# A change to a kernel

A Trainium2 kernel in Tile. Each change is traced through the code before it is run; then its result is given, and at the end why.

## The inputs

From the reference program:

~~~python
D_MODEL = 1024
BATCH = 1
SEQ = 1024
DEPTH = 1
N_HEADS_MLA = 8
QK_NOPE_DIM = 64
QK_ROPE_DIM = 32
V_HEAD_DIM = 64
Q_LORA_RANK = 384
KV_LORA_RANK = 256
D_MLA = N_HEADS_MLA * V_HEAD_DIM
N_CONV_GROUPS = 4
CONV_GROUP_DIM = 64
D_CONV = N_CONV_GROUPS * CONV_GROUP_DIM
CONV_WIDTH = 3
N_FOURIER_GROUPS = 4
FOURIER_GROUP_DIM = 64
D_FOURIER = N_FOURIER_GROUPS * FOURIER_GROUP_DIM
D_MIX = D_MLA + D_CONV + D_FOURIER
IN_SPLITS = (Q_LORA_RANK, KV_LORA_RANK, QK_ROPE_DIM, D_CONV, D_CONV, D_CONV, D_FOURIER)
D_IN = sum(IN_SPLITS)
N_EXPERT_GROUPS = 4
EXPERTS_PER_GROUP = 8
TOP_K_IN_GROUP = 2
D_EXPERT = 256
Q_BLOCK = 128
ROPE_THETA = 10000.0
LN_EPS = 1e-5
RMS_EPS = 1e-6
DEEPNORM_ALPHA = (2.0 * DEPTH) ** 0.25
DEEPNORM_BETA = (8.0 * DEPTH) ** -0.25
kernel_name = 'hybrid_mla_conv_fourier_hmoe_deepnorm_encoder'
_drawn_inputs = setup_inputs
def setup_inputs(seed: int = 0) -> dict:
    key = jax.random.key(seed)
    ks = jax.random.split(key, 24)
    f32 = jnp.float32
    L = DEPTH
    def nrm(k, shape, scale):
        return jax.random.normal(k, shape, f32) * scale
    return {
        'x': nrm(ks[0], (BATCH, SEQ, D_MODEL), 1.0),
        'ln_in_g': 1.0 + nrm(ks[1], (D_MODEL,), 0.02),
        'ln_in_b': nrm(ks[2], (D_MODEL,), 0.02),
        'w_in': nrm(ks[3], (L, D_MODEL, D_IN), D_MODEL ** -0.5),
        'g_q': 1.0 + nrm(ks[4], (L, Q_LORA_RANK), 0.02),
        'g_kv': 1.0 + nrm(ks[5], (L, KV_LORA_RANK), 0.02),
        'w_uq': nrm(ks[6], (L, Q_LORA_RANK, N_HEADS_MLA, QK_NOPE_DIM + QK_ROPE_DIM), Q_LORA_RANK ** -0.5),
        'w_ukv': nrm(ks[7], (L, KV_LORA_RANK, N_HEADS_MLA, QK_NOPE_DIM + V_HEAD_DIM), KV_LORA_RANK ** -0.5),
        'w_conv': nrm(ks[8], (L, CONV_WIDTH, D_CONV), CONV_WIDTH ** -0.5),
        'w_out': nrm(ks[9], (L, D_MIX, D_MODEL), DEEPNORM_BETA * D_MIX ** -0.5),
        'ln1_g': 1.0 + nrm(ks[10], (L, D_MODEL), 0.02),
        'ln1_b': nrm(ks[11], (L, D_MODEL), 0.02),
        'w_group': nrm(ks[12], (L, D_MODEL, N_EXPERT_GROUPS), D_MODEL ** -0.5),
        'b_group': nrm(ks[13], (L, N_EXPERT_GROUPS), 0.01),
        'w_router': nrm(ks[14], (L, D_MODEL, N_EXPERT_GROUPS, EXPERTS_PER_GROUP), D_MODEL ** -0.5),
        'b_router': nrm(ks[15], (L, N_EXPERT_GROUPS, EXPERTS_PER_GROUP), 0.01),
        'w_gate': nrm(ks[16], (L, N_EXPERT_GROUPS, EXPERTS_PER_GROUP, D_MODEL, D_EXPERT), D_MODEL ** -0.5),
        'w_up': nrm(ks[17], (L, N_EXPERT_GROUPS, EXPERTS_PER_GROUP, D_MODEL, D_EXPERT), D_MODEL ** -0.5),
        'w_down': nrm(ks[18], (L, N_EXPERT_GROUPS, EXPERTS_PER_GROUP, D_EXPERT, D_MODEL), DEEPNORM_BETA * D_EXPERT ** -0.5),
        'ln2_g': 1.0 + nrm(ks[19], (L, D_MODEL), 0.02),
        'ln2_b': nrm(ks[20], (L, D_MODEL), 0.02),
    }
def setup_inputs(seed=0):
    import zlib
    import numpy as np
    out = dict(_drawn_inputs(seed))
    spreads = {}
    factors = {'g_q': 8.0,
     'g_kv': 8.0,
     'b_group': 23.43,
     'b_router': 23.319,
     'ln2_g': 8.057,
     'ln2_b': 8.361}
    for name, (base, spread) in spreads.items():
        noise = np.random.default_rng([zlib.crc32(name.encode()), seed]).standard_normal(out[name].shape)
        drawn = base * np.exp(spread * noise) if base else spread * noise
        out[name] = jnp.asarray(drawn.astype(out[name].dtype))
    for name, factor in factors.items():
        out[name] = (out[name] * factor).astype(out[name].dtype)
    return out
~~~

## The kernel

This version passes the check below. Parts that the changes do not touch are left out, as marked.

~~~python
import numpy as np
from concourse import bass, mybir
F32 = mybir.dt.float32
F32R = mybir.dt.float32r
BF16 = mybir.dt.bfloat16
I32 = mybir.dt.int32
U32 = mybir.dt.uint32
AF = mybir.ActivationFunctionType
ALU = mybir.AluOpType
AX = mybir.AxisListType
PSUM = bass.MemoryType.PSUM
DRAM = bass.MemoryType.DRAM
P = 128
NTOK = 1024
D = 1024
NT = NTOK // P
KD = D // P
H = 8
QR = 384
KVR = 256
NE = 32
BLK = P
NOV = 15
EMPTY = 4096.0
ALPHA = 2.0 ** 0.25
SCALE = 96 ** -0.5
LN_EPS = 1e-5
RMS_EPS = 1e-6
RF = 4
NF = NTOK // RF
LEAD = 4
HOLD = 2
GA = 6
def constants():
# ... lines 35 to 39 left out
    c["ropec"] = np.ascontiguousarray(np.tile(np.concatenate([cos, cos], 0), (4, 1)).astype(np.float32))
    c["ropes"] = np.ascontiguousarray(np.tile(np.concatenate([-sin, sin], 0), (4, 1)).astype(np.float32))
    b = np.arange(NF).reshape(2, P)
    k2 = np.arange(NF)
    ft = np.zeros((RF, P, 2, 2, NF))
    for k1 in range(RF):
        for be in range(2):
            m = (b[be][:, None] * (k1 + RF * k2)[None, :]) % NTOK
            ph = 2 * np.pi * m / NTOK
            ft[k1, :, be, 0] = np.cos(ph)
            ft[k1, :, be, 1] = -np.sin(ph)
    c["ft"] = ft.astype(np.float32).reshape(RF, P, 4 * NF)
    i = np.arange(64)
    th = 2 * np.pi * ((i[:, None] * i[None, :]) % 64) / 64
# ... lines 54 to 69 left out
def layout(i):
# ... lines 71 to 73 left out
    bc = 672
    order = [w[:, 384:512], w[:, 512:640], w[:, 0:128], w[:, 128:256], w[:, 256:384], w[:, 1440:1568], w[:, 1568:1696]]
    for j in range(2):
        for s in (1, 2, 0):
            lo = bc + 256 * s + 128 * j
            order.append(w[:, lo:lo + 128])
    z["wt"] = np.stack([t.reshape(KD, P, P).transpose(1, 0, 2).reshape(P, KD * P) for t in order])
    wpe = np.concatenate([w[:, 640:672], w[:, 656:672], w[:, 640:656]], 1)
    z["wpe"] = wpe.reshape(KD, P, 64).transpose(1, 0, 2).reshape(P, KD * 64)
    def col(v):
        return v.reshape(-1, P).T
# ... lines 85 to 89 left out
    def wqt(cols):
        return cols.reshape(3, P, P).transpose(1, 0, 2).reshape(P, 3 * P)
    qt = [wqt(wq[:, 2 * hp:2 * hp + 2, :64].reshape(QR, P)) for hp in range(4)]
    qt += [wqt(wq[:, 4 * j:4 * j + 4, 64:].reshape(QR, P)) for j in range(2)]
    z["wq"] = np.stack(qt)
# ... lines 95 to 107 left out
def build(tc, nc, A, dbg=None, stop=None):
    import contextlib
    V, S, G, T = nc.vector, nc.scalar, nc.gpsimd, nc.tensor
    ctx = contextlib.ExitStack()
    cp = ctx.enter_context(tc.tile_pool(name="cp", bufs=1))
    tp = ctx.enter_context(tc.tile_pool(name="tp", bufs=1))
    sp = ctx.enter_context(tc.tile_pool(name="sp", bufs=2))
    dp = ctx.enter_context(tc.tile_pool(name="dp", bufs=1, space=DRAM))
    pp = ctx.enter_context(tc.tile_pool(name="pp", bufs=1, space=PSUM))
    SLOTS = {"W": 7, "H": 16, "L": 10, "O": 8, "M": 6}
    def dump(name, ap):
        if dbg and name in dbg:
            nc.sync.dma_start(A[name], ap)
    def f32(ap):
        return ap.bitcast(F32)
    def big(tag, name, dt=F32, shape=(P, 1024)):
        return tp.tile(list(shape), dt, name=name, tag=tag, bufs=SLOTS[tag])
    def acc(name="acc"):
        return pp.tile([P, 1024], F32, name=name, tag="acc", bufs=3)
    def sm(name="sm"):
        return pp.tile([P, 512], F32, name=name, tag="sm", bufs=2)
    def s2(name, shape=(P, 512)):
        return sp.tile(list(shape), F32, name=name, tag="s2", bufs=4)
    def qtile(name, dt=F32):
        return sp.tile([P, 512], dt, name=name, bufs=1)
    def split(src, hi, lo):
        S.activation(hi, src, AF.Copy)
        V.tensor_sub(lo, src, f32(hi))
    def mm3(out, lh, ll, rh, rl, start, stop):
        T.matmul(out, lh, rh, start=start, stop=False)
        T.matmul(out, lh, rl, start=False, stop=False)
        T.matmul(out, ll, rh, start=False, stop=stop)
    def half(i):
        return slice(512 * i, 512 * i + 512)
    def tok(t):
        return slice(t * P, (t + 1) * P)
    ident = cp.tile([P, P], F32, name="ident")
    nc.scalar.dma_start(ident, A["ident"])
    vec = cp.tile([P, 43], F32, name="vec")
# ... lines 147 to 150 left out
    eps = cp.tile([P, 2], F32, name="eps")
    V.memset(eps[:, 0:1], LN_EPS)
    V.memset(eps[:, 1:2], RMS_EPS)
    ones = cp.tile([P, P], F32, name="ones")
    V.memset(ones, 1.0)
    bd = big("L", "bd", F32, (P, 2 * P))
    negi = cp.tile([NT, NT], F32, name="negi")
    ah_d = dp.tile([NTOK, D], F32, name="ah_d")
    h1_d = dp.tile([NTOK, D], F32, name="h1_d")
    y_d = dp.tile([2 * NTOK, D], F32, name="y_d")
    def stats(src):
        st = sp.tile([P, 2, 6], F32, name="st", bufs=4)
        for j in range(2):
            V.bn_stats(st[:, j], src[:, half(j)])
        mv = sp.tile([P, 2], F32, name="mv", bufs=4)
        V.bn_aggr(mv, st)
        rs = sp.tile([P, 1], F32, name="rs", bufs=4)
        S.activation(rs, mv[:, 1:2], AF.Sqrt, bias=eps[:, 0:1])
        V.reciprocal(rs, rs)
        return mv[:, 0:1], rs
    hh = [big("H", f"hh{k}", F32R) for k in range(KD)]
# ... lines 172 to 174 left out
    def load_w(j):
        n = 512 if j == "pe" else 1024
        raw = big("W", "wr", F32, (P, n))
        nc.sync.dma_start(raw, A["wpe"] if j == "pe" else A["wt"][j])
        wts[j] = [raw, n]
    def split_w(j):
        raw, n = wts[j]
        wh, wl = big("W", "wh", F32R, (P, n)), big("W", "wl", F32R, (P, n))
        split(raw, wh, wl)
        wts[j] = (wh, wl)
# ... lines 185 to 197 left out
    def ln_tile(t):
        mu, rs = stats(xt[t])
        if t % 2 == 0:
            V.tensor_scalar(xt[t], xt[t], mu, rs, op0=ALU.subtract, op1=ALU.mult)
        else:
            nb = sp.tile([P, 1], F32, name="nb")
            V.tensor_scalar(nb, mu, rs, -1.0, op0=ALU.mult, op1=ALU.mult)
            S.activation(xt[t], xt[t], AF.Identity, bias=nb, scale=rs)
    def scaled_residual(t):
        al = big("M", "al")
        G.tensor_tensor(al, xt[t], ag, ALU.mult)
        G.tensor_tensor(al, al, ab, ALU.add)
        nc.sync.dma_start(ah_d[tok(t)], al)
    def transp(hf_, k):
        ps = sm("tr")
        for j in range(4):
            T.transpose(ps[:, tok(j)], xt[4 * hf_ + j][:, tok(k)], ident)
        h = s2("hf")
        S.activation(h, ps, AF.Identity, bias=lnb[:, k:k + 1], scale=lng[:, k:k + 1])
        V.tensor_copy(hh[k][:, half(hf_)], h)
        V.tensor_sub(hl[k][:, half(hf_)], h, f32(hh[k][:, half(hf_)]))
    IP = {}
    def inproj_half(j, i):
        wh, wl = wts[j]
        m = 64 if j == "pe" else P
        if j not in IP:
            IP[j] = acc("ip")
        for k in range(KD):
            mm3(IP[j][:m, half(i)], wh[:, k * m:(k + 1) * m], wl[:, k * m:(k + 1) * m], hh[k][:, half(i)],
                hl[k][:, half(i)], k == 0, k == KD - 1)
    def inproj(j):
        for i in range(2):
            inproj_half(j, i)
        return IP[j]
# ... lines 232 to 244 left out
    for k in range(KD):
        transp(1, k)
    S.activation(ag, ag, AF.Copy, scale=ALPHA)
    S.activation(ab, ab, AF.Copy, scale=ALPHA)
    for t in range(NT):
        scaled_residual(t)
# ... lines 251 to 253 left out
    load_w(1)
    oT = [None] * 8
    fu = []
    def fourier_in(ct, ps):
        fT = big("L", "fT")
        S.activation(fT, ps, AF.Copy)
        av = [big("L", "fa", F32, (P, 4, 256)) for _ in range(2)]
        for t in range(8):
            ps = sm("fc")
            T.matmul(ps[:, :256], fT[:, tok(t)], bd, start=True, stop=True)
            S.activation(av[t // 4][:, t % 4], ps[:, :256], AF.Copy)
        return av
    def butterfly(av):
        x02, x13 = (av[0][:, 0:2], av[1][:, 0:2]), (av[0][:, 2:4], av[1][:, 2:4])
        pm = [big("L", "fp", F32, (P, 2, 2, 256)) for _ in range(2)]
        p_, m_ = pm[0][:, 0], pm[0][:, 1]
        pp_, mm_ = pm[1][:, 0], pm[1][:, 1]
        G.tensor_tensor(p_, x02[0], x02[1], ALU.add)
        G.tensor_tensor(pp_, x13[0], x13[1], ALU.add)
        G.tensor_tensor(m_, x02[0], x02[1], ALU.subtract)
        G.tensor_tensor(mm_, x13[0], x13[1], ALU.subtract)
        u = [big("M", "fu", F32, (P, 2, 2, 256)) for _ in range(2)]
        us = [u[0][:, 0], u[0][:, 1], u[1][:, 0], u[1][:, 1]]
        G.tensor_tensor(us[0], p_, pp_, ALU.add)
        G.tensor_tensor(us[2], p_, pp_, ALU.subtract)
        G.tensor_tensor(us[1][:, :, 0:128], m_[:, :, 0:128], mm_[:, :, 128:256], ALU.subtract)
        G.tensor_tensor(us[1][:, :, 128:256], m_[:, :, 128:256], mm_[:, :, 0:128], ALU.add)
        G.tensor_tensor(us[3][:, :, 0:128], m_[:, :, 0:128], mm_[:, :, 128:256], ALU.add)
        G.tensor_tensor(us[3][:, :, 128:256], m_[:, :, 128:256], mm_[:, :, 0:128], ALU.subtract)
        fu.append(us)
    ft = {}
    def load_ft(k1):
        ft[k1] = big("W", "ftab", F32, (P, 2, 2, NF))
        nc.sync.dma_start(ft[k1].rearrange("p a b n -> p (a b n)"), A["ft"][k1])
    def fourier_out(k1):
        for ct in range(2):
            if oT[6 + ct] is None:
                oT[6 + ct] = big("O", "oF")
            ov = oT[6 + ct].rearrange("p (k r) -> p r k", r=RF)
            ps = sm("fy")
            n = 0
            for be in range(2):
                for ri in range(2):
                    T.matmul(ps[:, :NF], fu[ct][k1][:, be, 128 * ri:128 * ri + 128], ft[k1][:, be, ri], start=n == 0,
                             stop=n == 3)
                    n += 1
            S.activation(ov[:, k1], ps[:, :NF], AF.Copy)
    fa0 = fourier_in(0, IP[5])
    inproj_half(0, 0)
    fa1 = fourier_in(1, IP[6])
    inproj_half(0, 1)
    split_w(1)
    load_w(2)
    class Latent:
        def __init__(self, n):
            self.n, self.cf, self.sq = n, [], None
        def add(self, ps):
            c = big("O", "cf")
            V.tensor_copy(c, ps)
            s = big("O", "sq")
            S.activation(s, ps, AF.Square)
            if self.sq is not None:
                G.tensor_tensor(s, s, self.sq, ALU.add)
            self.sq = s
            self.cf.append(c)
        def norm(self):
            self.rst = big("O", "rst")
            for i in range(2):
                ps = sm("ms")
                T.matmul(ps, ones, self.sq[:, half(i)], start=True, stop=True)
                S.activation(self.rst[:, half(i)], ps, AF.Sqrt, bias=eps[:, 1:2], scale=1.0 / self.n)
                V.reciprocal(self.rst[:, half(i)], self.rst[:, half(i)])
        def done(self):
            out = []
            for c in self.cf:
                V.tensor_mul(c, c, self.rst)
                ch, cl = big("L", "ch", F32R), big("L", "cl", F32R)
                split(c, ch, cl)
                out.append((ch, cl))
            return out
# ... lines 334 to 355 left out
    ropek = [big("O", "ropek", F32, (32, 1024)) for _ in range(2)]
    nc.sync.dma_start(ropek[0], A["ropec"][0:32])
    nc.sync.dma_start(ropek[1], A["ropes"][0:32])
    inproj("pe")
    lq.norm()
# ... lines 361 to 363 left out
    V.tensor_add(kr, kr, k2)
    S.activation(kr, kr, AF.Copy, scale=SCALE)
    krs = big("O", "krs")
    krh, krl = krs[0:32], krs[32:64]
    S.activation(krh.bitcast(F32R), kr, AF.Copy)
    V.tensor_sub(krl, kr, krh)
    split_w(7)
# ... lines 371 to 373 left out
    cvs[0] = big("O", "cs")
    S.activation(cvs[0], IP[7], AF.Copy)
    cq = lq.done()
    split_w(8)
    load_w(9)
    def conv_mid(j, ps):
        up = big("O", "up")
        V.tensor_mul(up, ps, cvs[j])
        y = big("O", "oC")
        V.tensor_scalar(y, up, wconv[:, 3 * j + 1:3 * j + 2], None, op0=ALU.mult)
        V.scalar_tensor_tensor(y[:, 1:], up[:, :NTOK - 1], wconv[:, 3 * j:3 * j + 1], y[:, 1:], op0=ALU.mult, op1=ALU.add)
        V.scalar_tensor_tensor(y[:, :NTOK - 1], up[:, 1:], wconv[:, 3 * j + 2:3 * j + 3], y[:, :NTOK - 1],
                               op0=ALU.mult, op1=ALU.add)
        oT[4 + j] = y
    inproj(8)
    conv_mid(0, IP[8])
    split_w(9)
    load_w(10)
    inproj(9)
    V.tensor_mul(oT[4], IP[9], oT[4])
    split_w(10)
    load_w(11)
    inproj(10)
    cvs[1] = big("O", "cs")
    S.activation(cvs[1], IP[10], AF.Copy)
    split_w(11)
    load_w(12)
# ... lines 401 to 403 left out
    def load_kv(name, tag):
        raw = big("W", name + "r")
        nc.sync.dma_start(raw, A[name])
        rv = raw.rearrange("p (a k c) -> p a k c", k=2, c=P if name == "wk" else 512)
        for k in range(2):
            G.tensor_scalar(rv[:, :, k], rv[:, :, k], gkv[:, k:k + 1], 0.0, op0=ALU.mult, op1=ALU.add)
        h_, l_ = big(tag, name + "h", F32R), big(tag, name + "l", F32R)
        split(raw, h_, l_)
        return h_, l_
    wvh, wvl = load_kv("wv", "W")
    wkh, wkl = load_kv("wk", "M")
    inproj(12)
    V.tensor_mul(oT[5], IP[12], oT[5])
    for n, (ch, cl) in enumerate(ckv + cq):
        dump(f"cn{n}", f32(ch))
# ... lines 419 to 421 left out
    for s in range(2):
        d = {n: big("H", f"{n}{s}", F32R) for n in ("QO", "QOl", "KO", "KOl")}
        d.update(dE)
        sets.append(d)
    vv = [big("H", "v", F32, (P, 2, 512)) for _ in range(4)]
    def const_rows(d, e, zero, one, pe, eng=None):
        eng = eng or G
        for n in ("K" + e, "K" + e + "l", "Q" + e + "l"):
            eng.memset(f32(d[n][zero]), 0.0)
        eng.memset(f32(d["K" + e][one]), 1.0)
        V.tensor_copy(d["K" + e][pe], krh)
        V.tensor_copy(d["K" + e + "l"][pe], krl)
    def qw(j):
        raw = qtile("wqr")[:, :3 * P]
        nc.sync.dma_start(raw, A["wq"][j])
        for k in range(3):
            G.tensor_scalar(raw[:, tok(k)], raw[:, tok(k)], gq[:, k:k + 1], 0.0, op0=ALU.mult, op1=ALU.add)
        wh, wl = qtile("wqh", F32R)[:, :3 * P], qtile("wql", F32R)[:, :3 * P]
        split(raw, wh, wl)
        return wh, wl
    def qproj(w):
        ps = acc("qp")
        for i in range(2):
            for k in range(3):
                mm3(ps[:, half(i)], w[0][:, tok(k)], w[1][:, tok(k)], cq[k][0][:, half(i)], cq[k][1][:, half(i)],
                    k == 0, k == 2)
        return ps
    def qnope(hp, ps):
        d = sets[hp % 2]
        S.activation(d["QE"][0:64], ps[0:64], AF.Copy)
        V.tensor_sub(d["QEl"][0:64], ps[0:64], f32(d["QE"][0:64]))
        S.activation(d["QO"][64:128], ps[64:128], AF.Copy)
        V.tensor_sub(d["QOl"][64:128], ps[64:128], f32(d["QO"][64:128]))
    pes = []
    swap = [(i + 16) % 32 for i in range(32)]
    ropes = {}
    def qpe(ps):
        r1, r2 = big("W", "r1"), big("W", "r2")
        V.tensor_mul(r1, ps, ropes["c"])
        V.stream_shuffle(r2, ps, swap)
        V.tensor_mul(r2, r2, ropes["s"])
        G.tensor_tensor(r1, r1, r2, ALU.add)
        rh, rl = big("M", "rh", F32R), big("M", "rl", F32R)
        split(r1, rh, rl)
        pes.append((rh, rl))
    def place_pe(hp):
        d = sets[hp % 2]
        rh, rl = pes[hp // 2]
        b = 64 * (hp % 2)
        S.activation(d["QE"][64:96], f32(rh[b:b + 32]), AF.Copy)
        V.tensor_copy(d["QEl"][64:96], f32(rl[b:b + 32]))
        S.activation(d["QO"][0:32], f32(rh[b + 32:b + 64]), AF.Copy)
        V.tensor_copy(d["QOl"][0:32], f32(rl[b + 32:b + 64]))
    def kproj(hp):
        ps = acc("kp")
        for i in range(2):
            for k in range(2):
                ks = slice(hp * 256 + k * P, hp * 256 + (k + 1) * P)
                mm3(ps[:, half(i)], wkh[:, ks], wkl[:, ks], ckv[k][0][:, half(i)], ckv[k][1][:, half(i)], k == 0, k == 1)
        return ps
    def knope(hp, ps):
        d = sets[hp % 2]
        for n, r in (("KE", slice(0, 64)), ("KO", slice(64, 128))):
            S.activation(d[n][r], ps[r], AF.Copy, scale=SCALE)
            V.scalar_tensor_tensor(d[n + "l"][r], ps[r], SCALE, f32(d[n][r]), op0=ALU.mult, op1=ALU.subtract)
    def rows(h):
        if h % 2 == 0:
            return slice(0, 104), slice(96, 128), slice(96, 104)
        return slice(0, 128), slice(32, 64), slice(32, 40)
    def operands(h):
        d = sets[(h // 2) % 2]
        e = "E" if h % 2 == 0 else "O"
        return d["Q" + e], d["Q" + e + "l"], d["K" + e], d["K" + e + "l"]
    mxs = {}
    def max_tile(h, t):
        q, _, k, _ = operands(h)
        r, z, m = rows(h)
        if t == 0:
            G.memset(f32(q[z]), 0.0)
            mxs[h] = sp.tile([P, NT], F32, name="mx")
        ps = acc("mp")
        for i in range(2):
            T.matmul(ps[:, half(i)], q[r, tok(t)], k[r, half(i)], start=True, stop=True)
        V.tensor_reduce(mxs[h][:, t:t + 1], ps, AX.X, ALU.max)
    def max_rows(h):
        q = operands(h)[0]
        m = rows(h)[2]
        ps = sm("mt")
        T.transpose(ps[0:NT, 0:P], mxs[h], ident)
        V.tensor_tensor(q[m].rearrange("r (t j) -> r t j", t=NT),
                        negi[:, :, None].to_broadcast([NT, NT, P]),
                        ps[0:NT, None, 0:P].to_broadcast([NT, NT, P]), ALU.mult)
    def vproj(t):
        ps = sm("vp")
        for k in range(2):
            mm3(ps, ckv[k][0][:, tok(t)], ckv[k][1][:, tok(t)], wvh[:, half(k)], wvl[:, half(k)], k == 0, k == 1)
        S.activation(vv[t // 2][:, t % 2], ps, AF.Copy)
    pvs, prob, ssums = {}, {}, {}
    def score(h, t):
        q, ql, k, kl = operands(h)
        r = rows(h)[0]
        ps = acc("sc")
        for i in range(2):
            mm3(ps[:, half(i)], k[r, tok(t)], kl[r, tok(t)], q[r, half(i)], ql[r, half(i)], True, True)
        p = big("W", "p")
        S.activation(p, ps, AF.Exp)
        prob[h, t] = p
        if t == 1:
            ssums[h] = big("W", "ssum")
            G.tensor_tensor(ssums[h], prob[h, 0], p, ALU.add)
        elif t > 1:
            G.tensor_tensor(ssums[h], ssums[h], p, ALU.add)
    def pv(h, t):
        if t == 0:
            pvs[h] = sm("pv")
        p = prob.pop((h, t))
        for i in range(2):
            T.matmul(pvs[h][64 * i:64 * i + 64], vv[t // 2][:, t % 2, 64 * h:64 * h + 64], p[:, half(i)],
                     start=t == 0, stop=t == NT - 1)
    def finish(h):
        dn = sm("dn")
        for i in range(2):
            T.matmul(dn[64 * i:64 * i + 64], ones[:, 0:64], ssums[h][:, half(i)], start=True, stop=True)
        rec = s2("rec")
        V.reciprocal(rec, dn)
        if h % 2 == 0:
            oT[h // 2] = big("O", "oM")
        o = oT[h // 2][64 * (h % 2):64 * (h % 2) + 64]
        for i in range(2):
            hs = slice(64 * i, 64 * i + 64)
            V.tensor_mul(o[:, half(i)], pvs[h][hs], rec[hs])
    w0 = qw(0)
    w1 = qw(4)
    ropes["c"], ropes["s"] = big("W", "ropec"), big("W", "ropes")
    nc.sync.dma_start(ropes["c"], A["ropec"])
    nc.sync.dma_start(ropes["s"], A["ropes"])
    ps = qproj(w0)
    const_rows(sets[0], "E", slice(96, 128), slice(96, 104), slice(64, 96))
    qnope(0, ps)
    ps = kproj(0)
    knope(0, ps)
    ps = qproj(w1)
    qpe(ps)
    const_rows(sets[0], "O", slice(32, 64), slice(32, 40), slice(0, 32))
    w2 = qw(5)
    place_pe(0)
    for t in range(4):
        vproj(t)
    load_ft(0)
    load_ft(1)
    ps = qproj(w2)
    for t in range(4, 8):
        vproj(t)
    for t in range(4):
        max_tile(0, t)
    qpe(ps)
    for k1 in range(RF):
        if k1 >= 2:
            load_ft(k1)
        fourier_out(k1)
        max_tile(0, k1 + 4)
    const_rows(sets[1], "O", slice(32, 64), slice(32, 40), slice(0, 32))
    max_rows(0)
    woh, wol, wraw = [None] * KD, [None] * KD, [None] * KD
    def load_wo(m):
        wraw[m] = big("M", "wor")
        nc.sync.dma_start(wraw[m], A["wo"][m])
    def split_wo(m):
        woh[m], wol[m] = big("H", f"woh{m}", F32R), big("H", f"wol{m}", F32R)
        split(wraw[m], woh[m], wol[m])
    for h in range(H):
        if h == 6:
            for m in range(6):
                load_wo(m)
        nxt = h + 1
        odd = h % 2 == 1 and nxt < H
        hp = nxt // 2
        if odd:
            wn = qw(hp)
        for t in range(NT):
            score(h, t)
            if odd and t == 0:
                qnope(hp, qproj(wn))
            if odd and t == 1:
                knope(hp, kproj(hp))
                place_pe(hp)
            if nxt < H:
                lo = 3 if odd else 0
                for u in range(NT):
                    if min(6, lo + (u if not odd else u // 2)) == t:
                        max_tile(nxt, u)
                if t == 6:
                    max_rows(nxt)
            if t == 0 and h > 0:
                pv(h - 1, 6)
                pv(h - 1, 7)
            if t == 1 and h > 0:
                finish(h - 1)
            if t >= 2 and t % 2 == 0:
                pv(h, t - 2)
                pv(h, t - 1)
            if h == 6 and t in (3, 6):
                split_wo(t // 3 - 1)
            if h == 7 and t in (3, 6):
                split_wo(t // 3 + 1)
    pv(H - 1, 6)
    pv(H - 1, 7)
    finish(H - 1)
    for k in range(8):
        dump(f"oT{k}", oT[k])
    if stop == "1B":
        ctx.close()
        return
    for m in (6, 7):
        load_wo(m)
    g1, b1 = big("L", "g1"), big("L", "b1")
    nc.sync.dma_start(g1, A["rows"][2:3].to_broadcast([P, D]))
    nc.sync.dma_start(b1, A["rows"][3:4].to_broadcast([P, D]))
    io = cp.tile([P, 310], F32, name="io")
    nc.sync.dma_start(io, A["io"])
    iorow, tri = io[:, 0:128], io[:, 128:256]
    ids = io[:, 256:288].rearrange("p (j c t) -> p c j t", j=2, c=2)
    m128, n16 = io[:, 288:295], io[:, 295:310]
    kept_w = qtile("wql")
    wr = kept_w[:, :KD * 36].rearrange("p (k c) -> p k c", k=KD)
    nc.sync.dma_start(kept_w[:, :KD * 36], A["wr"])
    brt = cp.tile([P, 36], F32, name="brt")
    nc.sync.dma_start(brt, A["br"].to_broadcast([P, 36]))
    wcs = cp.tile([P, 36], F32, name="wcs")
    lg = cp.tile([P, NT, 40], F32, name="lg")
    V.memset(lg[:, :, 36:40], -3.0e38)
    oh, ol, al = {}, {}, {}
    def kept(shape, name, dt=F32):
        return cp.tile([P] + list(shape), dt, name=name)
    def view(v, **ns):
        ks = " ".join(ns)
        return v.rearrange(f"p ({ks}) -> p {ks}", **dict(list(ns.items())[1:]))
    def bc(ap, *shape):
        return ap.to_broadcast([P] + list(shape))
    OH = view(qtile("wqr"), c=2, t=NT, g=4, e=8)
    OHf = OH.rearrange("p c t g e -> p c t (g e)")
    cpre = qtile("wqh")
# ... lines 664 to 674 left out
    class Scratch:
        def __init__(self, name, n=1024):
            self.t, self.n, self.c = (big("W", name) if n > 512 else s2(name)), 0, n
        def __call__(self, *shape):
            n = int(np.prod(shape))
            v = self.t[:, self.n:self.n + n]
            self.n += n
            assert self.n <= self.c, (self.n, shape)
            return v if len(shape) == 1 else view(v, **{f"a{i}": k for i, k in enumerate(shape)})
    def router_constants():
        ps = sm("rb")
        wb = view(s2("wb")[:, :KD * 36], k=KD, c=36)
        V.tensor_tensor(wb, wr, l1b[:, :, None].to_broadcast([P, KD, 36]), ALU.mult)
        V.tensor_tensor(wr, wr, l1g[:, :, None].to_broadcast([P, KD, 36]), ALU.mult)
        red = s2("red")
        for n, w in enumerate((wb, wr)):
            V.tensor_reduce(red[:, 36 * n:36 * n + 36], w.rearrange("p k c -> p c k"), AX.X, ALU.add)
        T.matmul(ps[:, 0:72], ones, red[:, 0:72], start=True, stop=True)
        V.tensor_add(brt, ps[:, 0:36], brt)
        V.tensor_copy(wcs, ps[:, 36:72])
    def load_al(t):
        al[t] = big("M", "al2")
        nc.sync.dma_start(al[t], ah_d[tok(t)])
    def split_o(t):
        oh[t], ol[t] = big("W", "oh", F32R, (P, KD, P)), big("W", "ol", F32R, (P, KD, P))
        for m in (4, 5, 6, 7, 0, 1, 2, 3):
            S.activation(oh[t][:, m], oT[m][:, tok(t)], AF.Copy)
            V.tensor_sub(ol[t][:, m], oT[m][:, tok(t)], f32(oh[t][:, m]))
    def op_part(ps, t, m, i, first, last):
        mm3(ps[:, half(i)], oh[t][:, m], ol[t][:, m], woh[m][:, half(i)], wol[m][:, half(i)], first, last)
    class Token:
        def __init__(self, t):
            self.t = t
        def half(self, i):
            x = al[self.t]
            if i == 0:
                self.st = sp.tile([P, 2, 6], F32, name="st", bufs=4)
            V.tensor_add(x[:, half(i)], self.ps[i][:, half(i)], x[:, half(i)])
            V.bn_stats(self.st[:, i], x[:, half(i)])
        def norm(self):
            t, x = self.t, al[self.t]
            mv = sp.tile([P, 2], F32, name="mv", bufs=4)
            V.bn_aggr(mv, self.st)
            rs = self.rs = sp.tile([P, 1], F32, name="rs", bufs=4)
            S.activation(rs, mv[:, 1:2], AF.Sqrt, bias=eps[:, 0:1])
            V.reciprocal(rs, rs)
            nb = self.nb = sp.tile([P, 1], F32, name="nbm", bufs=4)
            V.tensor_scalar(nb, mv[:, 0:1], rs, -1.0, op0=ALU.mult, op1=ALU.mult)
            h1 = big("M", "h1")
            cut = 640 if t == NT - 1 else D
            for e, c in ((G, slice(0, cut)), (V, slice(cut, D))):
                if c.start < D:
# ... lines 727 to 731 left out
        def transpose(self, qs=(0, 1)):
            if qs[0] == 0:
                self.xT = big("W", "xT", F32, (P, KD, P))
            for q in qs:
                ps = sm("xtr")
                for k in range(4):
                    T.transpose(ps[:, tok(k)], al[self.t][:, tok(4 * q + k)], ident)
                S.activation(self.xT[:, 4 * q:4 * q + 4], view(ps, k=4, c=P), AF.Copy)
        def logits(self):
            ps = self.lg = sm("lg")[:, :36]
            for k in range(KD):
                T.matmul(ps, self.xT[:, k], wr[:, k], start=k == 0, stop=k == KD - 1)
        def choose(self):
# ... lines 745 to 761 left out
            if t == 0:
                V.tensor_copy(pre[:, 0], C[:, 0])
            else:
                V.tensor_tensor(pre[:, t], pre[:, t - 1], C[:, t], ALU.add)
        def place(self):
            t, s = self.t, self.s
            ps = sm("pos")[:, :NE]
            T.matmul(ps, ltb, C[:, t], start=True, stop=t == 0)
            if t > 0:
# ... lines 771 to 778 left out
        def table(self):
            ps = sm("tab")[:, :2 * NE]
            for c in range(2):
                T.matmul(ps, self.so[:, c], self.tv[:, c].rearrange("p j e -> p (j e)"), start=c == 0, stop=c == 1)
            if self.t == 0:
                V.tensor_copy(tabs, ps)
            elif self.t < NT - 1:
                V.tensor_tensor(tabs, ps, tabs, ALU.add)
            else:
                self.last = V.scalar_tensor_tensor(idx.rearrange("p j e -> p (j e)"), ps, EMPTY, tabs, op0=ALU.add, op1=ALU.add)
    def keep_scale(out, ix):
        V.tensor_tensor(out, ix[:, 1], ix[:, 0], ALU.subtract)
        V.tensor_scalar(out, out, -ALPHA / NTOK, ALPHA, op0=ALU.mult, op1=ALU.add)
    def combine_weights():
# ... lines 793 to 795 left out
        V.tensor_tensor(ex[:, :, 4], top[:, 1, :, 1], top[:, 1, :, 0], ALU.subtract)
        S.activation(ex, ex, AF.Exp)
        V.tensor_reduce(gs, ex[:, :, 0:4], AX.X, ALU.add)
        V.tensor_scalar(m1, ex[:, :, 4], 1.0, None, op0=ALU.add)
        V.tensor_tensor(m1, m1, gs, ALU.mult)
        V.reciprocal(wts_[:, 0], m1)
        V.tensor_tensor(wts_[:, 1], wts_[:, 0], ex[:, :, 4], ALU.mult)
        tv = view(s2("tv"), c=2, t=NT, e=NE)
        V.tensor_tensor(tv, OHf, bc(wts_[:, :, :, None], 2, NT, NE), ALU.mult)
        slot_sum(Scratch("cs")(8, P), ptok, lambda c, t: tv[:, c, t], NE, cw)
        keep_scale(cz, idx)
    def slot_rows(so, key, c):
        for t in range(NT):
            V.tensor_scalar(so[:, t], iorow, key[:, c, t:t + 1], None, op0=ALU.is_equal)
    def slot_mm(ps, so, val, c):
        for t in range(NT):
            T.matmul(ps, so[:, t], val(c, t), start=c + t == 0, stop=c + t == NT)
    def slot_sum(so, key, val, n, out):
        ps = sm("tab")[:, :n]
        for c in range(2):
            slot_rows(so, key, c)
            slot_mm(ps, so, val, c)
        V.tensor_copy(out, ps)
    STAGES = [[(Token.transpose, 2), (Token.logits, 6), (Token.choose, 6), (Token.place, 11), (Token.table, 14)],
# ... lines 820 to 842 left out
    for t in range(NT):
        d = max(part[t, i][-1] for i in range(2))
        for i in range(2):
            hooks.setdefault(part[t, i][-1] if t == NT - 1 else d, []).append((Token.half, t, i))
        hooks.setdefault(d, []).append((Token.norm, t))
        if t < NT - 1:
            for f, o in STAGES[t == NT - 2]:
                hooks.setdefault(d + o, []).append((f, t))
    load_al(1)
    with tc.manual_schedule(engines={mybir.EngineType.PE}):
        for n, (t, m, i) in enumerate(seq):
            if n == min(part[t, i][0] for i in range(2)):
                ps = acc("op")
                tk[t].ps = [ps, acc("op") if t == NT - 1 else ps]
                if t + 2 < NT:
                    load_al(t + 2)
# ... lines 859 to 872 left out
    if stop == "1C":
        ctx.close()
        return
    def overflow_counts():
        s, s3 = Scratch("ro"), Scratch("rx")
        q7, cnt = s(NE, 7), s(NE)
        ps = sm("cnt")
        T.matmul(ps[:, :NE], oneb, pre[:, NT - 1], start=True, stop=True)
        V.tensor_copy(cnt, ps[:, :NE])
# ... lines 882 to 886 left out
        V.tensor_copy(ovn, sa[:, 16:])
        cur, nxt = sa, sb
        for sh in (1, 2, 4, 8, 16):
            V.tensor_tensor(nxt[:, 16:], cur[:, 16:], cur[:, 16 - sh:16 - sh + NE], ALU.add)
            cur, nxt = nxt, cur
        end = cur[:, 16:]
        V.tensor_scalar(nov, end[:, NE - 1:NE], 1.0, None, op0=ALU.max)
# ... lines 894 to 896 left out
        V.tensor_reduce(ove_f, ovx, AX.X, ALU.add)
        V.tensor_scalar(ove, ove_f, float(NE - 1), None, op0=ALU.min)
        tmp, obt, qq, qd = s(2, NT, NE), s(2, NT), s3(2, NT, 7), s3(2, NT)
        V.tensor_tensor(tmp, OHf, bc(ovn[:, None, None, :], 2, NT, NE), ALU.mult)
# ... lines 901 to 905 left out
        V.tensor_scalar(qd, qd, 0.5, None, op0=ALU.is_gt)
        V.tensor_tensor(obt, obt, qd, ALU.mult)
        return obt
    def overflow_table(obt):
# ... lines 910 to 919 left out
        for c in range(2):
            ps = sm("tab")[:, :3 * NOV]
            for t in range(NT):
                T.matmul(ps, so[:, t], tv[:, c, t].rearrange("p j e -> p (j e)"), start=t == 0, stop=t == NT - 1)
            if c == 0:
# ... lines 925 to 927 left out
                yield
            else:
                V.tensor_tensor(tab.rearrange("p j e -> p (j e)"), ps, half_.rearrange("p j e -> p (j e)"), ALU.add)
        V.tensor_scalar(idxo, tab[:, 0:2], EMPTY, None, op0=ALU.add)
# ... lines 932 to 934 left out
    WTAGS = ["L"] * 8 + ["H"] * 16
    SPLITS = (0, 1, 2, 3, 4, 5)
    OVB = 4
    POOLLO = (1, 4)
    wcount = [0]
    def wtile(name):
        n = wcount[0]
        wcount[0] += 1
        return big(WTAGS[n % len(WTAGS)], name)
    EW, xe, scat = {}, {}, []
    def load_e(b, src, hold=6):
        EW[b] = [wtile("we") for _ in range(6)]
        fetch(b, src, hold)
    def fetch(b, src, hold=6):
        for j in range(6):
            n, o = ("wgu", 1024 * j) if j < 4 else ("wd", 1024 * (j - 4))
            with tc.issue_after(tk[NT - 1].stored.ins) if j >= hold else contextlib.nullcontext():
                nc.sync.dma_start(EW[b][j], src(n, slice(o, o + 1024)))
    def static_src(e):
        return lambda n, s: A[n][e][:, s]
    def dynamic_src(e):
        return lambda n, s: A[n][bass.ds(e, 1), :, s].rearrange("o p c -> p (o c)")
    def gather(b, g, idx):
        G.indirect_dma_start(out=g, out_offset=None, in_=h1_d, in_offset=bass.IndirectOffsetOnAxis(ap=idx, axis=0),
                             bounds_check=NTOK - 1, oob_is_err=False)
    ES = {}
    def split_e(b, j):
        if j not in SPLITS:
            ES[b, j] = EW[b][j], None
            return
        wh, wl = (big("W" if j == 4 else "O", n, F32R) for n in ("eh", "el"))
        S.activation(wh, EW[b][j], AF.Copy)
        (G if j in POOLLO else V).tensor_tensor(wl, EW[b][j], f32(wh), ALU.subtract)
        ES[b, j] = wh, wl
    def xtrans(b, g):
        xh, xl = big("W", "xe", F32R), big("W", "xe", F32R)
        for q in range(2):
            ps = sm("xtr")
            for k in range(4):
                T.transpose(ps[:, tok(k)], g[:, tok(4 * q + k)], ident)
            S.activation(xh[:, half(q)], ps, AF.Copy)
            V.tensor_sub(xl[:, half(q)], ps, f32(xh[:, half(q)]))
        xe[b] = xh, xl
    def emm(out, x, w, ks, cs, start, stop):
        mm3(out, x[0][:, ks], x[1][:, ks], w[0][:, cs], w[1][:, cs], start, stop)
    def gate_up(b):
        ps = acc("gu")
        for k in range(KD):
            emm(ps[:, 0:512], xe[b], ES[b, k // 2], tok(k), half(k % 2), k == 0, k == KD - 1)
        return ps
    def hidden(ps, w):
        sh = s2("sh")
        S.activation(sh[:, 0:256], ps[:, 0:256], AF.Silu)
        V.scalar_tensor_tensor(sh[:, 256:512], ps[:, 256:512], w, sh[:, 0:256], op0=ALU.mult, op1=ALU.mult)
        return sh[:, 256:512]
    HT = {}
    def htrans(b, hd):
        ps = sm("htr")
        for k in range(2):
            T.transpose(ps[:, tok(k)], hd[:, tok(k)], ident)
        hT = sp.tile([P, 512], F32R, name="hT", tag="s2", bufs=4)
        S.activation(hT[:, :256], ps[:, :256], AF.Copy)
        V.tensor_sub(hT[:, 256:], ps[:, :256], f32(hT[:, :256]))
        HT[b] = hT
    def down(b, g, z, idx):
        hT = HT.pop(b)
        ps = acc("dn")
        for i in range(2):
            for k in range(2):
                emm(ps[:, half(i)], (hT[:, 0:256], hT[:, 256:512]), ES[b, 4 + k], tok(k), half(i), k == 0, k == 1)
        y = big("M", "ye")
        V.scalar_tensor_tensor(y, g, z, ps, op0=ALU.mult, op1=ALU.add)
        return G.indirect_dma_start(out=y_d, out_offset=bass.IndirectOffsetOnAxis(ap=idx, axis=0), in_=y, in_offset=None,
                                    bounds_check=2 * NTOK - 1, oob_is_err=False)
    def column(t, b):
        return t[:, b:b + 1]
    NS = NE + 1
    stat = [(column(ig, b), column(isc, b), column(cw, b), column(cz, b)) for b in range(NE)]
    stat.append((idxo[:, 0, 0:1], idxo[:, 1, 0:1], column(cwo, 0), column(czo, 0)))
    gx = [big("M" if i < 4 else "L", f"gx{i}") for i in range(GA)]
    for i in range(GA):
        S.activation(gx[i], eps[:, 0:1].to_broadcast([P, D]), AF.Copy, scale=0.0)
    for b in range(NE):
        load_e(b, static_src(b), HOLD if b == 3 else 6)
    for b in range(GA):
        gather(b, gx[b], stat[b][0])
    with tc.issue_after(tk[NT - 1].last.ins):
        combine_weights()
    with tc.manual_schedule(engines={mybir.EngineType.PE}):
        xtrans(0, gx[0])
        for j in range(4):
# ... lines 1026 to 1061 left out
    with tc.For_i(1, n_ov, 1) as i:
# ... lines 1063 to 1065 left out
        ci, cf = sp.tile([P, 2], I32, name="ci"), sp.tile([P, 2], F32, name="cf")
# ... lines 1067 to 1078 left out
    for t in range(NT):
# ... lines 1080 to 1082 left out
        sc = sp.tile([P, 4], F32, name="sc", bufs=4)
        V.scalar_tensor_tensor(r, y0, 1.0, y1, op0=ALU.mult, op1=ALU.add, accum_out=sc[:, 0:1])
        V.tensor_scalar(sc[:, 1:2], sc[:, 0:1], -1.0 / D, None, op0=ALU.mult)
        junk = acc("junk")
        S.activation(junk, r, AF.Square, bias=sc[:, 1:2], accum_out=sc[:, 2:3])
# ... lines 1088 to 1093 left out
def kernel(**inputs):
# ... lines 1095 to 1100 left out
    for name, a in arrays.items():
        aps[name] = nc.dram_tensor(name, a.shape, mybir.dt.from_np(a.dtype), kind="ExternalInput").ap()
    aps["out"] = nc.dram_tensor("out", (NTOK, D), F32, kind="ExternalOutput").ap()
# ... lines 1104 to 1108 left out
~~~

## The check

Each version is built for the chip and then run in the instruction-level simulator with its race detector on. The run must end, and the outputs must be finite and agree with the reference within bounds. A version can fail by a data race, a semaphore race, a deadlock, NaN or inf, wrong values, a read of memory that it has not written, or a refusal by the build. The simulator fills memory that was never written with NaN and refuses most reads of bytes that still belong to an earlier tile. Tile gives a tile its slot at its first write; tiles of one tag take their slots in the order in which the code first writes them, while other ready work may be reordered; a deadlock over slots is found when the kernel is built.

## Change 1, to the kernel above

~~~diff
--- before.py
+++ after.py
@@ -285,19 +285,18 @@
     def load_ft(k1):
         ft[k1] = big("W", "ftab", F32, (P, 2, 2, NF))
         nc.sync.dma_start(ft[k1].rearrange("p a b n -> p (a b n)"), A["ft"][k1])
-    def fourier_out(k1):
-        for ct in range(2):
-            if oT[6 + ct] is None:
-                oT[6 + ct] = big("O", "oF")
-            ov = oT[6 + ct].rearrange("p (k r) -> p r k", r=RF)
-            ps = sm("fy")
-            n = 0
-            for be in range(2):
-                for ri in range(2):
-                    T.matmul(ps[:, :NF], fu[ct][k1][:, be, 128 * ri:128 * ri + 128], ft[k1][:, be, ri], start=n == 0,
-                             stop=n == 3)
-                    n += 1
-            S.activation(ov[:, k1], ps[:, :NF], AF.Copy)
+    def fourier_out(k1, ct):
+        if oT[6 + ct] is None:
+            oT[6 + ct] = big("O", "oF")
+        ov = oT[6 + ct].rearrange("p (k r) -> p r k", r=RF)
+        ps = sm("fy")
+        n = 0
+        for be in range(2):
+            for ri in range(2):
+                T.matmul(ps[:, :NF], fu[ct][k1][:, be, 128 * ri:128 * ri + 128], ft[k1][:, be, ri], start=n == 0,
+                         stop=n == 3)
+                n += 1
+        S.activation(ov[:, k1], ps[:, :NF], AF.Copy)
     fa0 = fourier_in(0, IP[5])
     inproj_half(0, 0)
     fa1 = fourier_in(1, IP[6])
@@ -455,13 +454,13 @@
     pes = []
     swap = [(i + 16) % 32 for i in range(32)]
     ropes = {}
-    def qpe(ps):
+    def qpe(ps, tag="M"):
         r1, r2 = big("W", "r1"), big("W", "r2")
         V.tensor_mul(r1, ps, ropes["c"])
         V.stream_shuffle(r2, ps, swap)
         V.tensor_mul(r2, r2, ropes["s"])
         G.tensor_tensor(r1, r1, r2, ALU.add)
-        rh, rl = big("M", "rh", F32R), big("M", "rl", F32R)
+        rh, rl = big(tag, "rh", F32R), big(tag, "rl", F32R)
         split(r1, rh, rl)
         pes.append((rh, rl))
     def place_pe(hp):
@@ -470,7 +469,10 @@
         b = 64 * (hp % 2)
         S.activation(d["QE"][64:96], f32(rh[b:b + 32]), AF.Copy)
         V.tensor_copy(d["QEl"][64:96], f32(rl[b:b + 32]))
-        S.activation(d["QO"][0:32], f32(rh[b + 32:b + 64]), AF.Copy)
+        if hp == 0:
+            G.tensor_copy(d["QO"][0:32], rh[b + 32:b + 64])
+        else:
+            S.activation(d["QO"][0:32], f32(rh[b + 32:b + 64]), AF.Copy)
         V.tensor_copy(d["QOl"][0:32], f32(rl[b + 32:b + 64]))
     def kproj(hp):
         ps = acc("kp")
@@ -512,7 +514,7 @@
                         negi[:, :, None].to_broadcast([NT, NT, P]),
                         ps[0:NT, None, 0:P].to_broadcast([NT, NT, P]), ALU.mult)
     def vproj(t):
-        ps = sm("vp")
+        ps = acc("vp")[:, 0:512] if t == 7 else sm("vp")
         for k in range(2):
             mm3(ps, ckv[k][0][:, tok(t)], ckv[k][1][:, tok(t)], wvh[:, half(k)], wvl[:, half(k)], k == 0, k == 1)
         S.activation(vv[t // 2][:, t % 2], ps, AF.Copy)
@@ -542,46 +544,49 @@
         dn = sm("dn")
         for i in range(2):
             T.matmul(dn[64 * i:64 * i + 64], ones[:, 0:64], ssums[h][:, half(i)], start=True, stop=True)
-        rec = s2("rec")
-        V.reciprocal(rec, dn)
+        num, rec = s2("num"), s2("rec")
+        S.activation(num, pvs[h], AF.Copy)
+        S.activation(rec, dn, AF.Copy)
+        for i in range(2):
+            V.reciprocal(rec[:, 256 * i:256 * i + 256], rec[:, 256 * i:256 * i + 256])
         if h % 2 == 0:
             oT[h // 2] = big("O", "oM")
         o = oT[h // 2][64 * (h % 2):64 * (h % 2) + 64]
         for i in range(2):
             hs = slice(64 * i, 64 * i + 64)
-            V.tensor_mul(o[:, half(i)], pvs[h][hs], rec[hs])
-    w0 = qw(0)
+            V.tensor_mul(o[:, half(i)], num[hs], rec[hs])
     w1 = qw(4)
-    ropes["c"], ropes["s"] = big("W", "ropec"), big("W", "ropes")
+    ropes["c"], ropes["s"] = big("O", "ropec"), big("O", "ropes")
     nc.sync.dma_start(ropes["c"], A["ropec"])
     nc.sync.dma_start(ropes["s"], A["ropes"])
-    ps = qproj(w0)
+    order = contextlib.ExitStack()
+    order.enter_context(tc.manual_schedule(engines={mybir.EngineType.PE}))
+    qpe(qproj(w1), "O")
+    w0 = qw(0)
     const_rows(sets[0], "E", slice(96, 128), slice(96, 104), slice(64, 96))
-    qnope(0, ps)
-    ps = kproj(0)
-    knope(0, ps)
-    ps = qproj(w1)
-    qpe(ps)
+    knope(0, kproj(0))
+    for t in range(2):
+        vproj(t)
+    qnope(0, qproj(w0))
     const_rows(sets[0], "O", slice(32, 64), slice(32, 40), slice(0, 32))
+    place_pe(0)
     w2 = qw(5)
-    place_pe(0)
-    for t in range(4):
-        vproj(t)
     load_ft(0)
     load_ft(1)
-    ps = qproj(w2)
-    for t in range(4, 8):
+    for t in range(2, 6):
         vproj(t)
-    for t in range(4):
-        max_tile(0, t)
-    qpe(ps)
     for k1 in range(RF):
         if k1 >= 2:
             load_ft(k1)
-        fourier_out(k1)
-        max_tile(0, k1 + 4)
+        for ct in range(2):
+            max_tile(0, 2 * k1 + ct)
+            fourier_out(k1, ct)
     const_rows(sets[1], "O", slice(32, 64), slice(32, 40), slice(0, 32))
+    warm = sp.tile([P, 1], F32, name="warm", bufs=1)
+    S.activation(warm, eps[:, 0:1], AF.Exp)
+    vproj(6)
     max_rows(0)
+    vproj(7)
     woh, wol, wraw = [None] * KD, [None] * KD, [None] * KD
     def load_wo(m):
         wraw[m] = big("M", "wor")
@@ -589,37 +594,42 @@
     def split_wo(m):
         woh[m], wol[m] = big("H", f"woh{m}", F32R), big("H", f"wol{m}", F32R)
         split(wraw[m], woh[m], wol[m])
+    MAXES = [{0: (0,), 1: (1,), 2: (2,), 3: (3, 4), 4: (5,), 5: (6, 7)}, {3: (0, 1), 4: (2, 3), 5: (4, 5), 6: (6, 7)}]
+    wn = None
     for h in range(H):
         if h == 6:
             for m in range(6):
                 load_wo(m)
         nxt = h + 1
         odd = h % 2 == 1 and nxt < H
-        hp = nxt // 2
-        if odd:
-            wn = qw(hp)
+        early = h % 2 == 0 and nxt < H - 1
         for t in range(NT):
             score(h, t)
+            if h == 0 and t == 2:
+                qpe(qproj(w2))
             if odd and t == 0:
-                qnope(hp, qproj(wn))
-            if odd and t == 1:
-                knope(hp, kproj(hp))
-                place_pe(hp)
-            if nxt < H:
-                lo = 3 if odd else 0
-                for u in range(NT):
-                    if min(6, lo + (u if not odd else u // 2)) == t:
-                        max_tile(nxt, u)
-                if t == 6:
-                    max_rows(nxt)
-            if t == 0 and h > 0:
-                pv(h - 1, 6)
-                pv(h - 1, 7)
-            if t == 1 and h > 0:
+                knope(nxt // 2, kproj(nxt // 2))
+                place_pe(nxt // 2)
+            us = MAXES[h % 2].get(t, ()) if nxt < H else ()
+            for u in us[:1]:
+                max_tile(nxt, u)
+            if h % 2 == 1 and t < 2:
+                pv(h - 1, 6 + t)
+            if h > 0 and t == 2:
                 finish(h - 1)
-            if t >= 2 and t % 2 == 0:
+            if t >= 2:
                 pv(h, t - 2)
-                pv(h, t - 1)
+            for u in us[1:]:
+                max_tile(nxt, u)
+            if nxt < H and t == 6 + h % 2:
+                max_rows(nxt)
+            if early and t == 4:
+                wn = qw(nxt // 2 + 1)
+            if early and t == 7:
+                qnope(nxt // 2 + 1, qproj(wn))
+            if odd and t == 7:
+                pv(h, 6)
+                pv(h, 7)
             if h == 6 and t in (3, 6):
                 split_wo(t // 3 - 1)
             if h == 7 and t in (3, 6):
@@ -627,6 +637,7 @@
     pv(H - 1, 6)
     pv(H - 1, 7)
     finish(H - 1)
+    order.close()
     for k in range(8):
         dump(f"oT{k}", oT[k])
     if stop == "1B":
~~~

### Trace

1. The hunks, in order.
   - `fourier_out` now handles one `ct` per call ("O" oF tiles, one `sm` each).
   - `qpe` gains a tag for `rh`, `rl`.
   - `place_pe(0)` copies one piece on GpSimd.
   - `vproj(7)` uses an `acc` tile.
   - `finish` copies `pvs` and `dn` to two `s2` tiles and inverts in SBUF.
   - The prologue is reordered, PE is put under `manual_schedule`, `ropec`/`ropes` and the first `rh`/`rl` move to "O", and a `warm` tile appears.
   - The head loop moves max tiles, `pv`, `qnope`, `knope` and `finish`; `order.close()` ends the manual order.

2. `fourier_out(k1, ct)`: both `ct` are called for k1 = 0..3, so all 8 strided parts of the two oF tiles are still written. Each group has start at n = 0 and stop at n = 3 on a fresh `sm` tile. `ft[k1]` for k1 = 2, 3 is loaded before its call. Closed.

3. Is tag "O" (8 slots) overfilled? At `fourier_out(0, 1)` the tiles with readers still to come in code are oC x2, `krs`, `ropec`, `ropes`, `rh`, `rl` and oF6. That is 8, so oF7 is a ninth. `ropec`/`ropes` are read again at h = 0, t = 2, and `rh`/`rl` at h = 1, so those cannot leave in time under the fixed PE order. `krs` has its last reader in `const_rows(sets[1], "O", ...)`, written after the Fourier loop. Does that reader depend on blocked work? It consists of GpSimd memsets and two Vector copies from `krh`, `krl` into `sets[1]` tiles, none of them on PE.

4. The destinations of step 3 are in "H". Their earlier first writes are `sets[0]`, the E tiles and vv0..vv2. The vv2 writes follow `vproj(4)`, ahead of the Fourier matmuls on PE. Old `hh` tiles are finished with `inproj(12)`. The 8 O-side set tiles and 4 `vv` leave room for 4 more in 16; the lines that make `dE` are left out, but "O" must end with eight `oT` tiles, so `dE` cannot sit there through head 6. Only PE is under `manual_schedule`, so `const_rows` is ready work that passes the waiting Scalar copy. It frees `krs`, and oF7 takes that slot. PE may stall after two `sm` tiles fill, but nothing in the release needs PE. No cycle follows.

5. "O" later: oM for head 0 is first written in `finish(0)` at h = 1, t = 2. `qpe(qproj(w2))` ran at h = 0, t = 2, and `place_pe(1)` at h = 1, t = 0, so the four rope-related tiles are gone. The final set is oC 2 + oF 2 + oM 4 = 8.

6. "M" (6 slots): `wkh`, `wkl` plus four `fu` tiles fill it until the last Fourier call. The second `rh`, `rl` come at h = 0, t = 2, after that. At h = 6 the six `wor` loads need all slots; `kproj(3)` and `place_pe(3)` both ran at h = 5. Closed.

7. "W" (7 slots): `wvh`, `wvl`, r1, r2 and ft0..ft3 make 8, but r1, r2 leave after `split`, which precedes the Fourier calls and depends on none of them. `vproj(7)` ends `wv` before `score(0, 0)`. At h = 0, t = 2: p0, p1, ssum, p2, r1, r2 are 6, then `pv(0, 0)` frees one. At h odd, t = 1: `prob` 7 of the last head, its ssum, two new p and the new ssum are 5, with `prob` 6 possibly still leaving. Fits.

8. Are all `pv` trips present? For every h, t = 2..7 give 0..5. Even heads get 6 and 7 at t = 0, 1 of the next head. Odd heads 1, 3, 5 get them at t = 7, and head 7 after the loop. `finish(h - 1)` at t = 2 follows all of these. `sm` has two slots: pv and dn at that point, then pv(h, 0) takes a slot after the `num` copy releases the old one. `mt` at t = 6 or 7 uses the slot beside pv. No cycle.

9. Max tiles: even h covers 0, 1, 2, 3, 4, 5, 6, 7 by t = 5 and transposes at t = 6; odd h covers 0..7 by t = 6 and transposes at t = 7. h = 7 has none. `max_rows(0)` follows all eight tiles of head 0.

10. Does the early `qnope` overwrite a live Q? The E tiles are shared through `d.update(dE)`. At h = 0, 2, 4 the call stands after `score(h, 7)`, the last reader of QE for that even head. It also writes the other set's QO: at h = 2 this is `sets[0]`, whose last reader was head 1. `knope` at odd t = 0 writes shared KE after the even head and the other set's KO. `place_pe` fills the rope rows before the first max at t = 3. Tile orders the write-after-read. Closed.

11. Query weights: `qw` order is 4, 0, 5, 1, 2, 3, each in single-buffer tiles. Each `qproj` stands before the next `qw`: w2 is used at h = 0, t = 2, and `qw(1)` comes at t = 4. `pes[0]` is still weight 4 and `pes[1]` weight 5. Closed.

12. `G.tensor_copy(d["QO"][0:32], rh[32:64])`: SBUF on both sides, F32R on both sides, aligned starts, and the values were already rounded by `split`. `split_e` already lets GpSimd write an F32R output. GpSimd with shifted partitions is not forbidden in the Trainium skill, though it is not expressly allowed either; a small builder risk remains. The producer is Scalar, so Tile supplies the wait.

13. `finish`: `num[hs]` and `rec[hs]` start on the same partition, 0 or 64, so the Trainium skill's warning on two SBUF inputs in different quadrants does not apply. Both copies cover [128, 512], and each reciprocal half of 256 columns is filled first. Two `s2` tiles fit in four. PSUM is read by Scalar after the matmuls, under Tile dependencies.

14. `vproj(7)` uses one 512-column bank of an `acc` tile and is copied whole into `vv[3]`. `warm` reads `eps` and adds only a few bytes; it is never read. Since it computes Exp of a finite constant, it gives no NaN.

15. Weighing: the riskiest new access is the first write of oF7, closed by the PE-free `const_rows(sets[1], "O", ...)` that releases `krs`. The second is the GpSimd partition-shifting copy. Nothing printed leads to a failure, so the expectation is a pass.

Verdict before the run: it passes the check (chance of passing: 82 in 100).

### Result

The version passed the check.

## Why change 1 passed

A near version deadlocked:

~~~text
DeadlockException: Deadlock detected!
Tile g1_2993 (needed by I-2995, InstDMACopy from kernel.py::639) is waiting for a slot of tag 'L' of pool 'tp' (bufs=10); all of that tag's slots are held by ch_1027, ch_1032, ch_1037, ch_823, ch_828, cl_1028, cl_1033, cl_1038, cl_824, cl_829.
Tile rh_1402 (needed by I-1404, InstActivation from kernel.py::134) is waiting for a slot of tag 'M' of pool 'tp' (bufs=6); all of that tag's slots are held by fu_672, fu_673, fu_760, fu_761, wkh_1292, wkl_1293.
[cut]
~~~

From that version to this one (the hunks that bear on the fault; 6 others are left out):

~~~diff
--- before.py
+++ after.py
@@ -455,5 +455,5 @@
     swap = [(i + 16) % 32 for i in range(32)]
     ropes = {}
-    def qpe(ps):
+    def qpe(ps, tag="M"):
         r1, r2 = big("W", "r1"), big("W", "r2")
         V.tensor_mul(r1, ps, ropes["c"])
@@ -461,5 +461,5 @@
         V.tensor_mul(r2, r2, ropes["s"])
         G.tensor_tensor(r1, r1, r2, ALU.add)
-        rh, rl = big("M", "rh", F32R), big("M", "rl", F32R)
+        rh, rl = big(tag, "rh", F32R), big(tag, "rl", F32R)
         split(r1, rh, rl)
         pes.append((rh, rl))
@@ -554,13 +557,15 @@
             V.tensor_mul(o[:, half(i)], num[hs], rec[hs])
     w1 = qw(4)
-    ropes["c"], ropes["s"] = big("W", "ropec"), big("W", "ropes")
+    ropes["c"], ropes["s"] = big("O", "ropec"), big("O", "ropes")
     nc.sync.dma_start(ropes["c"], A["ropec"])
     nc.sync.dma_start(ropes["s"], A["ropes"])
     order = contextlib.ExitStack()
     order.enter_context(tc.manual_schedule(engines={mybir.EngineType.PE}))
-    qpe(qproj(w1))
+    qpe(qproj(w1), "O")
     w0 = qw(0)
     const_rows(sets[0], "E", slice(96, 128), slice(96, 104), slice(64, 96))
     knope(0, kproj(0))
+    for t in range(2):
+        vproj(t)
     qnope(0, qproj(w0))
     const_rows(sets[0], "O", slice(32, 64), slice(32, 40), slice(0, 32))
~~~

The easiest place to break was the first `rh`, `rl` pair. `place_pe(0)` copies it into the Q tiles, of which `max_tile(0, 0)` reads QE. Under `tc.manual_schedule` on PE, that max tile stands ahead of `fourier_out(0, 0)`.

Tag "M" has 6 slots. `wkh` and `wkl` are needed until `kproj(3)`, and four `fu` tiles are needed by the Fourier matmuls. The earliest `fu` release is after `fourier_out(1, 0)`, the last reader of that channel's `u[0]`.

The near version called `qpe(qproj(w1))`, so `rh` needed "M". The message shows `rh_1402` waiting, with all six slots held by `fu_672, fu_673, fu_760, fu_761, wkh_1292, wkl_1293`. It names no `qpe` call; likely this is the first one, since no `fu` tile has been freed. The cycle is then: `rh` waits for `fu`, `fu` for Fourier, Fourier for the max tile, and the max tile for `rh`. The wait of `g1` on "L" is likely downstream.

`qpe(qproj(w1), "O")` with `big(tag, "rh", F32R)` breaks it. In the earlier passing kernel PE had no manual order there, so Fourier matmuls could run ahead. The deciding rule, that a slot is freed only after its tile's last use, which for `fu` is a Fourier matmul that the fixed PE order puts behind `max_tile(0, 0)`, is supported by the code and the message.

On a chip. No chip run of this version is shown, and a pass in the simulator leaves that open.

The trace in hindsight. Steps 3 to 6 carried the forecast through slot counts. The "O" count holds: seven tiles plus oF6 make 8, and `krs` leaves for oF7.

Step 6 is false in "fill it until the last Fourier call": the first `fu` slot frees after `fourier_out(1, 0)`. It treats only the second pair in "M" and never says why the first had to leave it: `max_tile(0, 0)` precedes Fourier on PE. So step 15 ranks oF7 above the dependency that the near version broke.

Steps 3 and 4 rest partly on left-out lines about `dE` and on ready work passing a wait. The pass settles in the checker the oF7 slot and the builder doubt of step 12 about the GpSimd copy.

To carry over. When an engine's order is fixed by `manual_schedule`, check for each tile needed by an early instruction on it that its tag has a slot not held by tiles whose last readers stand later in that order.
